# A change to a kernel

A Trainium2 kernel in Tile. Each change is traced through the code before it is run; then its result is given, and at the end why.

## The inputs

From the reference program:

~~~python
D_MODEL = 2048
BATCH = 1
SEQ = 128
DEPTH = 2
DEC_BATCH = 1
DEC_SEQ = 128
PAST_LEN = 128
GRID_W = 64
A_WIDTH = 1024
A_HEADS = 8
A_DK = A_WIDTH // A_HEADS
A_DV = A_WIDTH // A_HEADS
B_WIDTH = 1024
B_GROUPS = 4
B_CHUNK = 128
C_GROUPS = 4
SCAN_CHUNK = 64
D_FF = 5632
CONV_W = 3
N_HGRN_LAYERS = (DEPTH + 1) // 2
IN_WIDTH_0 = 5 * A_WIDTH + 2 * B_WIDTH
IN_SPLITS = (A_WIDTH, 2 * A_WIDTH, 3 * A_WIDTH, 4 * A_WIDTH, 5 * A_WIDTH, 5 * A_WIDTH + B_WIDTH)
EPS = 1e-6
kernel_name = 'hybrid_hgrn2_gmlp_fnet_convffn_diffusion_step'
_first_inputs = setup_inputs
_narrow_inputs = setup_inputs
~~~

The reference program's inputs, by name, type and shape:

~~~text
x_prompt: float32 [1, 128, 2048]
x_sample: float32 [1, 128, 2048]
state_l0_hgrn: float32 [1, 2, 8, 128, 128]
c: float32 [1, 2048]
c_ctx: float32 [2048]
mod_w_0: float32 [2048, 12288]
mod_b_0: float32 [12288]
norm1_0: float32 [2048]
w_in_0: float32 [2048, 7168]
hgrn_lb: float32 [2, 2, 1024]
hgrn_gnorm_0: float32 [128]
gmlp_vnorm_0: float32 [1024]
gmlp_ws_0: float32 [4, 128, 128]
gmlp_bs_0: float32 [4, 128]
w_out_0: float32 [2048, 2048]
norm2_0: float32 [2048]
ffn_up_0: float32 [2048, 11264]
ffn_conv_w_0: float32 [3, 11264]
ffn_conv_b_0: float32 [11264]
ffn_down_0: float32 [5632, 2048]
mod_w_1: float32 [2048, 12288]
mod_b_1: float32 [12288]
norm1_1: float32 [2048]
w_out_1: float32 [2048, 2048]
norm2_1: float32 [2048]
ffn_up_1: float32 [2048, 11264]
ffn_conv_w_1: float32 [3, 11264]
ffn_conv_b_1: float32 [11264]
ffn_down_1: float32 [5632, 2048]
final_norm: float32 [2048]
~~~

## The kernel

This version passes the check below. Parts that the changes do not touch are left out, as marked.

~~~python
from collections import deque
from contextlib import ExitStack
import numpy as np
import concourse.bass as bass
import concourse.tile as tile
from concourse import mybir
from concourse._compat import with_exitstack
# ... lines 8 to 13 stand in the diff
P = 128
D = 2048
KD = D // P
T = 256
HEADS = 8
FF = 5632
NFT = FF // P
# ... lines 21 to 33 stand in the diff
C_LB = C_MODB + 2 * 96
C_GN = C_LB + 32
C_VN = C_GN + 1
N_CST = C_VN + 8
# ... lines 38 to 52 stand in the diff
        self.units.append([ap, len(steps), None, pool, len(self.order[pool])])
        self.order[pool].append(u)
        for s in steps:
            s["u"] = u
            self.steps.append(s)
    def call(self, fn):
        self.steps.append(dict(kind="call", fn=fn))
    def run(self):
        nc = self.nc
        todo = [s for s in self.steps if s["kind"] == "main"]
        state = dict(split=0, dma=0)
# ... lines 64 to 73 stand in the diff
            self.units[s["u"]][1] -= 1
            loads()
        def split_next():
            s = todo[state["split"]]
            if s["u"] >= state["dma"]:
                return False
            raw = self.units[s["u"]][2]
            wh = self.hl_pool.tile([P, 2, 512], F32R, tag="wh", name="wh")
# ... lines 82 to 95 stand in the diff
            if s["kind"] == "call":
                s["fn"]()
            elif s["kind"] == "ahead":
                while state["split"] < done + s["n"] and split_next():
                    pass
            elif s["kind"] == "raw":
                loaded(s)
                s["fn"](self.units[s["u"]][2])
                used(s)
# ... lines 105 to 120 stand in the diff
                done += 1
# ... lines 122 to 128 stand in the diff
                f = q.popleft()
                if f is None:
                    break
                f()
    def flush(self):
        while self.bg or self.tails:
            self.some()
        self.hurry()
    def hurry(self):
        while self.soon:
            self.soon.popleft()()
    def until(self, flag):
        while flag not in self.flags:
            assert self.bg or self.tails, flag
            self.some()
    def flag(self, name, queue=None):
        (self.bg if queue is None else queue).append(lambda: self.flags.add(name))
@with_exitstack
def backbone_kernel(ctx: ExitStack, tc: tile.TileContext, a: dict):
    nc = tc.nc
    const = ctx.enter_context(tc.tile_pool(name="const", bufs=1))
    raw_pool = ctx.enter_context(tc.tile_pool(name="raw", bufs=RAW_BUFS))
    hl_pool = ctx.enter_context(tc.tile_pool(name="hl", bufs=HL_BUFS))
    tmp = ctx.enter_context(tc.tile_pool(name="tmp", bufs=2))
    acc_pool = ctx.enter_context(tc.tile_pool(name="acc", bufs=ACC_BUFS, space=PSUM))
    misc_pool = ctx.enter_context(tc.tile_pool(name="misc", bufs=MISC_BUFS, space=PSUM))
    mod_pool = ctx.enter_context(tc.tile_pool(name="modacc", bufs=1, space=PSUM))
    phase = ExitStack()
    def mod_bank():
        return mod_pool.tile([P, 512], F32, tag="modacc", name="modacc")
    def misc():
        return misc_pool.tile([P, 512], F32, tag="misc", name="misc")
    def acc():
        return acc_pool.tile([P, 512], F32, tag="acc", name="acc")
    X = const.tile([P, KD, T], F32, name="X")
    H = const.tile([P, KD, 512], F32R, name="H")
    held = {}
    late = {}
    cst = const.tile([P, N_CST], F32, name="cst")
# ... lines 168 to 180 stand in the diff
        return held["G0"][:, i]
    def vec(c, n=1):
        return cst[:, c : c + n]
    def setup():
        early = st.pools["early"]
        cond = early.tile([P, 2, KD], F32, tag="cond", name="cond", bufs=1)
        nc.sync.dma_start(out=cond, in_=a["cond"])
        nc.sync.dma_start(out=cst, in_=a["cst"])
        nc.sync.dma_start(out=ident, in_=a["ident"])
        for i in range(4):
# ... lines 191 to 198 stand in the diff
        nc.vector.tensor_max(out=top, in0=raw_lb[:, :, 0], in1=raw_lb[:, :, 1])
        for j in range(2):
            nc.vector.tensor_sub(out=lbt[:, j], in0=raw_lb[:, :, j], in1=top)
        nc.scalar.activation(out=lbt, in_=lbt, func=AF.Exp)
        nc.vector.tensor_add(out=top, in0=lbt[:, 0], in1=lbt[:, 1])
        nc.vector.reciprocal(out=top, in_=top)
        nc.vector.tensor_mul(out=lb[:, 0], in0=lbt[:, 0], in1=top)
        nc.vector.tensor_scalar(
            out=lb[:, 1], in0=lb[:, 0], scalar1=-1.0, scalar2=1.0, op0=ALU.mult, op1=ALU.add
        )
        for g in range(2):
            nc.scalar.activation(out=cs[:, :, 3 + 4 * g], in_=cond[:, g], func=AF.Silu)
        for i in range(4):
            sq = early.tile([P, 4 * T], F32, tag="xsq", name="xsq", bufs=1)
            x4 = X[:, 4 * i : 4 * i + 4].rearrange("p k t -> p (k t)")
# ... lines 214 to 223 left out
    def setup_mixers(pool):
# ... lines 225 to 228 left out
        nc.gpsimd.tensor_copy(out=t, in_=mx["cmask"])
        t = mx["zeros"] = pool.tile([P, P], F32R, tag="zeros", name="zeros")
        nc.gpsimd.tensor_scalar(out=t, in0=ident, scalar1=0.0, scalar2=None, op0=ALU.mult)
        t = mx["starts"] = pool.tile([P, T], F32, tag="starts", name="starts")
# ... lines 233 to 239 stand in the diff
            for c in range(n):
                cc = slice(c * P, (c + 1) * P)
                nc.tensor.transpose(col[:, cc], ms[:, cc], ident)
            store(col[:, : n * P].rearrange("p (c j r) -> p r c j", j=4, r=32)[:, 0:rows])
        st.soon.append(close)
    def mod_first(kt0, n):
        ps = []
        width = n * P
        per = 2048 // width
        steps = KD // per
        def store(col):
            out = mods[:, 0:2, :, kt0 : kt0 + n]
            for g in range(2):
                nc.vector.tensor_reduce(
                    out=out[:, :, g], in_=col[:, 4 * g : 4 * g + 2], op=ALU.add, axis=mybir.AxisListType.X
                )
            bias = vec(C_MODB, 32).rearrange("p (s k) -> p s k", s=2)[:, :, kt0 : kt0 + n]
            for g in range(2):
                nc.vector.tensor_tensor(out=out[:, :, g], in0=out[:, :, g], in1=bias, op=ALU.add)
        def unit(s, u):
            def fn(raw):
                if s == 0 and u == 0:
                    ps.append(mod_bank())
                for k in range(per):
                    j = k % 4
                    nc.tensor.matmul(
                        ps[0][32 * j : 32 * j + 32, :width],
                        lhsT=cs[:, per * u + k, 3 - s : 35 - s],
                        rhs=raw[:, width * k : width * (k + 1)],
                        start=(s == 0 and u == 0 and k < 4),
                        stop=(s == 1 and u == steps - 1 and k >= per - 4),
                    )
                if s == 1 and u == steps - 1:
                    mod_close(ps[0], n, 8, store)
            return fn
        i0 = kt0 * 2
        for s in range(2):
            for u in range(steps):
                yield a["mod0"][i0 + s * steps + u], [dict(kind="raw", fn=unit(s, u))]
# ... lines 279 to 352 stand in the diff
    mod_todo = deque(mod_units())
    mod_rate = [0.0, 0.0]
# ... lines 355 to 361 stand in the diff
    def share_mods():
        mod_rate[1] += mod_rate[0]
        while mod_rate[1] >= 1.0:
            mod_rate[1] -= 1.0
            put_mod()
    stat = {}
    def add_square(t):
        if t == 0:
            stat["late"] = []
        if t >= 12:
            sq = late["pool"].tile([P, T], F32, tag="sq4", name="sq4", bufs=4)
            nc.scalar.activation(out=sq, in_=X[:, t], func=AF.Square)
            stat["late"].append(sq)
            return
        sq = tmp.tile([P, T], F32, tag="sq", name="sq")
        nc.gpsimd.tensor_tensor(out=sq, in0=X[:, t], in1=X[:, t], op=ALU.mult)
        if t == 0:
            nc.gpsimd.tensor_copy(out=ssum, in_=sq)
        else:
            nc.gpsimd.tensor_tensor(out=ssum, in0=ssum, in1=sq, op=ALU.add)
    def rsqrt_mean(sums, n, width):
        v = tmp.tile([P, width], F32, tag=f"rv{width}", name="rv")
        y = tmp.tile([P, width], F32, tag=f"ry{width}", name="ry")
        r = tmp.tile([P, width], F32, tag=f"rr{width}", name="rr")
        nc.vector.tensor_scalar(
            out=v, in0=sums, scalar1=1.0 / n, scalar2=EPS, op0=ALU.mult, op1=ALU.add
# ... lines 388 to 390 left out
        nc.vector.scalar_tensor_tensor(
            out=r, in0=y, scalar=-0.5, in1=y, op0=ALU.mult, op1=ALU.mult
        )
        nc.vector.tensor_mul(out=r, in0=r, in1=v)
        nc.vector.scalar_tensor_tensor(out=r, in0=r, scalar=1.5, in1=y, op0=ALU.add, op1=ALU.mult)
        return r
    def spread(r):
        out = []
        for g in range(r.shape[1]):
            d = tmp.tile([P, P], F32, tag="rd", name="rd", bufs=4)
            nc.vector.tensor_scalar_mul(d, ones, r[:, g : g + 1])
            out.append(d)
        return out
    def across(ps, spreads):
        for g, d in enumerate(spreads):
            nc.tensor.matmul(ps[:, g * P : (g + 1) * P], lhsT=d, rhs=ident, start=True, stop=True)
    def sum_tokens(x, first, last):
        if first:
            stat["ps"] = misc()
        for g in range(2):
            nc.tensor.matmul(
# ... lines 412 to 414 left out
                start=(first and g == 0),
                stop=(last and g == 1),
                skip_group_check=True,
            )
    def norm_rows():
        d = spread(rsqrt_mean(stat["ps"][:, 0:2], D, 2))
        def rows():
            ps = misc()
            across(ps, d)
            nc.scalar.copy(out=rstd, in_=ps[:, 0:T])
        return rows
    def set_amul(gain, sec, k0=0, n=KD):
        nc.vector.scalar_tensor_tensor(
            out=amul[:, :, k0 : k0 + n],
            in0=mods[:, sec, :, k0 : k0 + n],
            scalar=1.0,
            in1=vec(gain + k0, n).unsqueeze(1).to_broadcast([P, 2, n]),
            op0=ALU.add,
            op1=ALU.mult,
        )
    def put_norm(gain, sec=None, ahead=HL_BUFS):
        rows = []
# ... lines 437 to 442 stand in the diff
                sum_tokens(x, i == 0, i == len(parts) - 1)
            rows.append(norm_rows())
        for _ in range(FILL[0]):
            put_mod()
        st.steps.append(dict(kind="ahead", n=ahead))
        st.call(sums)
# ... lines 449 to 454 stand in the diff
        nc.vector.tensor_tensor(
            out=out[:, n : 2 * n], in0=src, in1=out[:, 0:n].bitcast(F32), op=ALU.subtract
# ... lines 457 to 475 stand in the diff
        def pre(kts):
            while len(made) < min(upto, kts[0] + 6):
                make_h(len(made), shift)
                made.append(0)
        return pre
    HI, LO = slice(0, T), slice(T, 512)
    def t_products(ps, wh, wl, rhs, kts, first, last):
        for j in range(4):
            b, jj = divmod(j, 2)
            c = slice(j * P, (j + 1) * P)
            for i, kt in enumerate(kts):
                for n, (w, xs) in enumerate(((wh, HI), (wh, LO), (wl, HI))):
                    nc.tensor.matmul(
                        ps[b][:, jj * T : (jj + 1) * T],
                        lhsT=w[:, i, c],
                        rhs=rhs(kt)[:, xs],
                        start=(kt == first and n == 0 and jj == 0),
                        stop=(kt == last and n == 2 and jj == 1),
                        skip_group_check=True,
                    )
    def n_products(ps, wh, wl, rhs, kts, first, last):
        for g in range(2):
            hi, lo = slice(g * P, (g + 1) * P), slice(T + g * P, T + (g + 1) * P)
            for i, kt in enumerate(kts):
                for n, (xs, w) in enumerate(((hi, wh), (hi, wl), (lo, wh))):
                    nc.tensor.matmul(
                        ps[g][:, :],
                        lhsT=rhs(kt)[:, xs],
                        rhs=w[:, i, :],
                        start=(kt == first and n == 0),
                        stop=(kt == last and n == 2),
                    )
    def put_unit(ap, kt0, first, last, products, rhs, ps, end, pre=None):
        steps = []
        for half in range(ap.shape[-1] // 1024):
            kts = (kt0 + 2 * half, kt0 + 2 * half + 1)
            def fn(wh, wl, kts=kts):
                if kts[0] == first:
# ... lines 514 to 522 left out
    def put_group(weight, index, nk, products, rhs, end, pre=None, after=None):
        ps = []
# ... lines 525 to 531 left out
    def put_mixers():
# ... lines 533 to 535 left out
            def tile(*args, **kw):
                return held["mixers"].tile(*args, **{"bufs": 1, **kw})
# ... lines 538 to 547 left out
        def store(out, ps, spill, func, queue=st.bg, front=False):
# ... lines 549 to 560 left out
        def end_z(pair):
            def end(ps, spill=None):
# ... lines 563 to 587 left out
        def end_t(name, block, func):
            def end(ps, spill=None):
# ... lines 590 to 595 left out
        def end_v(block):
            def end(ps, spill=None):
# ... lines 598 to 610 left out
        def queue_head(pair, hh, pt):
# ... lines 612 to 616 left out
            scale = float(P) ** -0.5
# ... lines 618 to 625 left out
            def scan():
# ... lines 627 to 629 left out
                for d in range(2):
                    step = 1 if d == 0 else -1
# ... lines 632 to 639 left out
            def diffs():
                Dt, E = alloc("D", [P, 2, T]), alloc("E", [P, 2, T])
                for d in range(2):
                    b = chunks(t["B"][:, d])
                    ref, end = (31, 32)[d], (63, 0)[d]
# ... lines 645 to 662 left out
                nc.gpsimd.tensor_tensor(out=t["D"], in0=K, in1=t["D"], op=ALU.mult)
# ... lines 664 to 672 left out
            def scores():
                ps, kt = misc(), misc()
                nc.tensor.matmul(ps[:, :], lhsT=mx["zeros"], rhs=H[:, 0], start=True, stop=True)
                for g in range(2):
                    for d in range(2):
                        s = slice(g * P, (g + 1) * P)
                        nc.tensor.transpose(kt[:, part(g, d)], t["E"][:, d, s], ident)
                        for ch in range(2):
                            o0 = 64 * ch
                            e, l = (0, 32) if d == 0 else (32, 0)
                            for j0, jn, i0 in ((0, 64, l), (e, 32, e)):
                                j0, i0 = o0 + j0, o0 + i0
                                nc.tensor.matmul(
# ... lines 686 to 690 left out
                                    skip_group_check=True,
# ... lines 692 to 694 left out
            def states():
# ... lines 696 to 707 left out
                for d in range(2):
                    end = (63, 0)[d]
                    first, second = 64 * d + end, 64 * (1 - d) + end
# ... lines 711 to 729 left out
            def outputs():
                o = misc()
                for g in range(2):
# ... lines 733 to 741 left out
                    for i, (r, lhsT, rhs) in enumerate(seq):
                        nc.tensor.matmul(
# ... lines 744 to 748 left out
                            skip_group_check=True,
# ... lines 750 to 760 left out
            def squares():
                if hh == 0:
                    pt["ps"] = misc()
                for g in range(2):
                    nc.tensor.matmul(
# ... lines 766 to 770 left out
                        skip_group_check=True,
                    )
            def sums():
                pt["r"] = rsqrt_mean(pt["ps"][:, 0:4], P, 4)
                pt["d"] = spread(pt["r"])
            def rows():
# ... lines 777 to 795 left out
        def end_vb(block):
            def end(ps, spill=None):
# ... lines 798 to 816 left out
                def mix(i):
                    m = misc()
                    gi = 2 * block + i
# ... lines 820 to 850 left out
        order = []
# ... lines 852 to 857 left out
        spill = const.tile([P, N_SPILL, 2, 512], F32, tag="g0", name="spill")
        pss = [[] for _ in range(N_SPILL)]
        def to_spill(i, first):
            def end(ps):
                for b in range(2):
                    if first:
                        nc.scalar.copy(out=spill[:, i, b], in_=ps[b])
                    else:
                        nc.vector.tensor_tensor(
                            out=spill[:, i, b], in0=ps[b], in1=spill[:, i, b], op=ALU.add
                        )
            return end
        kt0 = 0
        for s, n in enumerate(CHUNKS):
            final = s == len(CHUNKS) - 1
            waiting = deque() if final else deque(mod_first(kt0 + n, CHUNKS[s + 1]))
            every = -(-len(waiting) // (N_SPILL - 2))
            if final:
                st.call(begin)
            for i in range(N_SPILL):
                products, end = order[i]
                done = (
                    (lambda ps, i=i, end=end: end(ps, spill[:, i])) if final else to_spill(i, s == 0)
# ... lines 881 to 884 left out
                put_unit(ap, kt0, kt0, kt0 + n - 1, products, hk, pss[i], done)
                for _ in range(every):
                    if waiting:
                        st.unit(*waiting.popleft(), pool="early")
                        if not waiting:
                            st.call(lambda k=kt0 + n, m=CHUNKS[s + 1]: st.soon.extend(stage_h(k, m)))
# ... lines 891 to 894 left out
        st.call(open_g0)
        for i in range(N_SPILL, len(order)):
            products, end = order[i]
            put_group(a["w_in"], 4 * i, KD, products, hk, end)
    def stage_h(kt0, n):
        out = [lambda: set_amul(C_N1[0], 1, kt0, n)]
        return out + [lambda kt=kt: make_h(kt, 0) for kt in range(kt0, kt0 + n)]
# ... lines 902 to 907 stand in the diff
                        s = slice(g * P, (g + 1) * P)
                        z = ps[j // 2][:, (j % 2) * T + g * P : (j % 2) * T + (g + 1) * P]
                        nc.vector.scalar_tensor_tensor(
                            out=X[:, t, s],
                            in0=z,
                            scalar=mods[:, sec, g, t : t + 1],
                            in1=X[:, t, s],
                            op0=ALU.mult,
                            op1=ALU.add,
# ... lines 917 to 919 left out
            put_group(
                weight,
                base + cg * (nk // 4),
                nk,
                t_products,
                rhs,
                end,
                None,
# ... lines 928 to 965 stand in the diff
        pre = pre_h(6 * layer + 3)
        for part, nt in enumerate(CUTS):
            for gi in range(nt // 2):
                def end(ps, gi=gi, tile0=tile0):
# ... lines 970 to 985 stand in the diff
                    a["up"][layer],
                    base_up,
                    KD,
                    t_products,
                    hk,
                    end,
                    pre if part == 0 and gi == 0 else None,
                )
                base_up += 4
            put_mods_through(6 * layer + 5)
            put_projection(a["down"][layer], nt, g0, 6 * layer + 5, part == 2, base_down)
            base_down += nt
            tile0 += nt
# ... lines 999 to 1005 stand in the diff
            ps = acc()
            hi, lo = slice(g * P, (g + 1) * P), slice(T + g * P, T + (g + 1) * P)
            for k in range(4):
                for m, (xs, w) in enumerate(((hi, 0), (lo, 0), (hi, 1))):
# ... lines 1010 to 1020 stand in the diff
            nc.scalar.copy(out=ab[:, 257:512], in_=ps[:, 257:512])
            nc.vector.tensor_copy(out=a3[:, 0:1], in_=ps[:, 256:257])
            nc.vector.tensor_copy(out=a3[:, 1:P], in_=ps[:, 1:P])
            return ab, a3
        def stage2(n, ab, a3):
            cg, g = divmod(n, 2)
            y = misc()
            for i, (l, r, sgn) in enumerate(
                (
                    (ab[:, 0:128], ab[:, 256:384], 1),
                    (ab[:, 128:256], ab[:, 384:512], 1),
                    (a3, ab[:, 256:384], 2),
                    (ab[:, 128:256], ab[:, 384:512], 2),
                )
            ):
                c = slice(i * P, (i + 1) * P)
                nc.tensor.matmul(y[:, c], lhsT=l, rhs=late["pos"][:, 0], start=True, stop=False)
                nc.tensor.matmul(y[:, c], lhsT=r, rhs=late["pos"][:, sgn], start=False, stop=True)
            yv = y.rearrange("p (i n) -> p i n", i=4)
            out_h = held["G0"][:, 4 * cg : 4 * cg + 4, g * P : (g + 1) * P]
            nc.scalar.copy(out=out_h, in_=yv)
            nc.vector.tensor_tensor(
                out=held["G0"][:, 4 * cg : 4 * cg + 4, T + g * P : T + (g + 1) * P],
                in0=yv,
# ... lines 1045 to 1052 stand in the diff
            for n in range(9):
                now = stage1(n) if n < 8 else None
                for kt in range(2 * n + 4, min(KD, 2 * n + 6)):
                    make_h(kt, 6)
                if prev:
# ... lines 1058 to 1063 stand in the diff
                nc.vector.scalar_tensor_tensor(
                    out=X[:, kt], in0=X[:, kt], scalar=vec(C_FIN + kt), in1=rstd, op0=ALU.mult, op1=ALU.mult
                )
            else:
                nc.scalar.mul(X[:, kt], X[:, kt], vec(C_FIN + kt))
                nc.gpsimd.tensor_tensor(out=X[:, kt], in0=X[:, kt], in1=rstd, op=ALU.mult)
            if kt % 2 == 1:
                eng = nc.sync if kt % 4 == 1 else nc.scalar
                eng.dma_start(out=a["out_y"][:, kt - 1 : kt + 1], in_=X[:, kt - 1 : kt + 1])
    early = ExitStack()
    st.pools["early"] = early.enter_context(tc.tile_pool(name="early", bufs=EARLY_BUFS))
    setup()
    for n, (ap, steps) in enumerate(mod_first(0, CHUNKS[0])):
        st.unit(ap, steps, pool=("raw", "early")[n % 2])
    st.call(lambda: (st.soon.extend(stage_h(0, CHUNKS[0])), st.hurry()))
    mod_rate[0] = 1.0
    put_mixers()
    put_mods_through(2)
    def reload_x():
        st.flush()
        phase.close()
        open_late()
        nc.scalar.dma_start(out=X, in_=a["x"])
    put_projection(a["w_out"][0], KD, g0, 2, True, after=reload_x)
    put_mods_through(4)
    put_norm(C_N2[0], 4)
    mod_rate[0] = 0.62
    put_ffn(0)
    put_mods_through(7)
    put_norm(C_N1[1], 7)
    put_fourier()
    put_mods_through(8)
    put_projection(a["w_out"][1], KD, g0, 8, True)
    put_mods_through(10)
    put_norm(C_N2[1], 10)
    mod_rate[0] = 0.34
    put_ffn(1)
    put_norm(None, ahead=0)
    st.call(finish)
    st.run()
def _host(inputs):
    x = {k: np.asarray(v) for k, v in inputs.items()}
    def per_channel(v):
        return v.reshape(-1, P).T
    def units(w, order):
        k, n = w.shape[0], len(order)
        w = w[:, order].reshape(k // 512, 4, P, n // 512, 512)
        return np.ascontiguousarray(w.transpose(3, 0, 2, 1, 4)).reshape(-1, P, 2048)
# ... lines 1112 to 1115 left out
    cst.append(per_channel(x["final_norm"]))
    cst += [per_channel(x[f"mod_b_{l}"]) for l in range(2)]
    cw = []
    for l in range(2):
        taps = np.concatenate([x[f"ffn_conv_w_{l}"], x[f"ffn_conv_b_{l}"][None]], 0)
        cw.append(taps.reshape(4, 2 * NFT, P).transpose(2, 1, 0).reshape(P, -1))
    a["cw"] = np.concatenate(cw, 1)
    cst.append(x["hgrn_lb"].reshape(2, 2, HEADS, P).transpose(3, 0, 1, 2).reshape(P, 32))
# ... lines 1124 to 1129 stand in the diff
        [x[n][0].reshape(P, KD, P).transpose(2, 1, 0) for n in ("x_prompt", "x_sample")], 2
    )
    a["s0"] = x["state_l0_hgrn"][0].transpose(1, 2, 0, 3)
    a["wsT"] = x["gmlp_ws_0"].transpose(2, 0, 1)
    a["bs"] = np.broadcast_to(x["gmlp_bs_0"][None], (P, 4, P))
    plain = np.arange(D)
# ... lines 1136 to 1143 stand in the diff
            w = x["mod_w_0"][:, D * i + c0 : D * i + c0 + n * P].reshape(-1, 16 // n, P, n * P)
            mod.append(w.transpose(0, 2, 1, 3).reshape(-1, P, 2048))
        c0 += n * P
    a["mod0"] = np.concatenate(mod, 0)
    head = np.arange(P)
    def cols(base, tiles):
        return np.concatenate([base + P * t + head for t in tiles])
    A = 1024
    order = []
    for b in range(2):
        blk = range(4 * b, 4 * b + 4)
        def z(pair):
            hs = (2 * pair, 2 * pair + 1)
            return np.concatenate([cols(A, hs), cols(2 * A, hs)])
        order += [z(2 * b), cols(0, blk), cols(3 * A, blk)]
        rest = [z(2 * b + 1), cols(4 * A, blk)]
        order += rest if b == 0 else rest[::-1]
        order += [cols(5 * A, blk), cols(6 * A, blk)]
    a["w_in"] = units(x["w_in_0"], np.concatenate(order))
    rows = np.empty(D, np.int64)
    for t in range(8):
        rows[SLOT_A[t] * P : (SLOT_A[t] + 1) * P] = P * t + head
        rows[SLOT_B[t] * P : (SLOT_B[t] + 1) * P] = A + P * t + head
    p = np.arange(P)
    m = np.concatenate([p, P + p, np.where(p == 0, 256, 512 - p), 384 - p])
    rows1 = np.concatenate([512 * cg + m for cg in range(4)])
    a["w_out"] = np.stack(
        [units(x["w_out_0"][rows], plain), units(x["w_out_1"][rows1], plain)]
    )
    ups, downs = [], []
    for l in range(2):
        order = []
        for i in range(NFT // 2):
            order += [cols(0, (2 * i, 2 * i + 1)), cols(FF, (2 * i, 2 * i + 1))]
        ups.append(units(x[f"ffn_up_{l}"], np.concatenate(order)))
        w = x[f"ffn_down_{l}"]
        cuts = np.cumsum(CUTS[:-1]) * P
        downs.append(np.concatenate([units(v, plain) for v in np.split(w, cuts)]))
# ... lines 1182 to 1184 left out
    same = (j // 64) == (i // 64)
# ... lines 1186 to 1191 left out
    dft = np.concatenate([np.cos(ang), np.sin(ang)[:, 1:256]], 1).astype(np.float32)
# ... lines 1193 to 1214 left out
~~~

## The check

Each version is built for the chip and then run in the instruction-level simulator with its race detector on. The run must end, and the outputs must be finite and agree with the reference within bounds. A version can fail by a data race, a semaphore race, a deadlock, NaN or inf, wrong values, a read of memory that it has not written, or a refusal by the build. The simulator fills memory that was never written with NaN and refuses most reads of bytes that still belong to an earlier tile. Tile gives a tile its slot at its first write; tiles of one tag take their slots in the order in which the code first writes them, while other ready work may be reordered; a deadlock over slots is found when the kernel is built.

## Change 1, to the kernel above

~~~diff
--- before.py
+++ after.py
@@ -8,6 +8,7 @@
 F32 = mybir.dt.float32
 F32R = mybir.dt.float32r
 U8 = mybir.dt.uint8
+BF16 = mybir.dt.bfloat16
 AF = mybir.ActivationFunctionType
 ALU = mybir.AluOpType
 PSUM = bass.MemoryType.PSUM
@@ -21,13 +22,17 @@
 CUTS = (16, 16, 12)
 EPS = 1e-6
 N_SPILL = 7
+C_BUFS = 4
+ROWS_POOL = "rows"
+SCALE_DVE = {0, 1}
+AFFINE_DVE = set()
 CHUNKS = (2, 2, 4, 4, 4)
 RAW_BUFS = 4
 EARLY_BUFS = 4
-HL_BUFS = 4
+HL_BUFS = 3
 ACC_BUFS = 4
 FILL = (2, 2)
-DVE_MODS = set()
+DVE_MODS = {21,22,24,26,28,30,32,34,36,38,40,42,45,47}
 MISC_BUFS = 3
 C_N1, C_N2, C_FIN = (0, 32), (16, 48), 64
 C_MODB = 80
@@ -38,15 +43,18 @@
 SLOT_B = (0, 1, 2, 3, 12, 13, 14, 15)
 SLOT_A = (4, 5, 6, 7, 8, 9, 10, 11)
 class Stream:
-    def __init__(self, nc, raw_pool, hl_pool):
-        self.nc, self.hl_pool = nc, hl_pool
+    def __init__(self, tc, raw_pool, hl_pool):
+        self.tc, self.nc, self.hl_pool = tc, tc.nc, hl_pool
+        self.last_split = None
         self.pools = {"raw": raw_pool}
-        self.order = {"raw": [], "early": []}
+        self.bufs = {"raw": RAW_BUFS, "early": EARLY_BUFS, "rows": 1}
+        self.order = {p: [] for p in self.bufs}
         self.steps = []
         self.units = []
         self.bg = deque()
         self.tails = deque()
         self.soon = deque()
+        self.slow = deque()
         self.flags = set()
     def unit(self, ap, steps, pool="raw"):
         u = len(self.units)
@@ -64,10 +72,10 @@
         def loads():
             while state["dma"] < len(self.units):
                 u = self.units[state["dma"]]
-                before = u[4] - (RAW_BUFS if u[3] == "raw" else EARLY_BUFS)
+                before = u[4] - self.bufs[u[3]]
                 if before >= 0 and self.units[self.order[u[3]][before]][1]:
                     break
-                u[2] = self.pools[u[3]].tile([P, 2048], F32, tag=u[3], name=u[3])
+                u[2] = self.pools[u[3]].tile([P, 2048], F32, tag=u[3], name=u[3], bufs=self.bufs[u[3]])
                 nc.sync.dma_start(out=u[2][:, : u[0].shape[-1]], in_=u[0])
                 state["dma"] += 1
         def used(s):
@@ -82,14 +90,14 @@
             wl = self.hl_pool.tile([P, 2, 512], F32R, tag="wl", name="wl")
             r = raw[:, s["half"] * 1024 : (s["half"] + 1) * 1024].rearrange("p (k n) -> p k n", k=2)
             nc.scalar.copy(out=wh, in_=r)
-            nc.vector.tensor_tensor(out=wl, in0=r, in1=wh.bitcast(F32), op=ALU.subtract)
+            self.last_split = nc.vector.tensor_tensor(out=wl, in0=r, in1=wh.bitcast(F32), op=ALU.subtract).ins
             s["w"] = (wh, wl)
             state["split"] += 1
             used(s)
             return True
         def loaded(s):
             while s["u"] >= state["dma"]:
-                self.soon.popleft()()
+                self.next_slow() if self.slow else self.soon.popleft()()
         done = 0
         loads()
         for s in self.steps:
@@ -105,16 +113,16 @@
             elif s["kind"] == "pieces":
                 loaded(s)
                 pieces, end = s["fn"](self.units[s["u"]][2])
-                self.soon.extend(pieces[:-1])
-                self.soon.append(lambda f=pieces[-1], s=s: (f(), used(s)))
+                self.slow.extend(pieces[:-1])
+                self.slow.append(lambda f=pieces[-1], s=s: (f(), used(s)))
                 if end:
-                    self.soon.append(end)
+                    self.slow.append(end)
             else:
                 while state["split"] < min(len(todo), done + HL_BUFS) and split_next():
                     pass
                 while "w" not in s:
                     if not split_next():
-                        self.soon.popleft()()
+                        self.next_slow() if self.slow else self.soon.popleft()()
                 if s["pre"]:
                     s["pre"]()
                 s["fn"](*s.pop("w"))
@@ -122,7 +130,18 @@
                 for _ in range(1 + (len(self.soon) > 3)):
                     if self.soon:
                         self.soon.popleft()()
+                if self.slow:
+                    self.next_slow()
                 self.some()
+    def next_slow(self):
+        with self.tc.issue_after(self.last_split):
+            self.slow.popleft()()
+    def finish_slow(self):
+        while self.slow:
+            self.next_slow()
+    def need(self, flag):
+        while flag not in self.flags and (self.slow or self.soon):
+            self.next_slow() if self.slow else self.soon.popleft()()
     def some(self):
         for q in (self.tails, self.bg):
             while q:
@@ -168,13 +187,12 @@
     mods = const.tile([P, 12, 2, KD], F32, name="mods")
     amul = const.tile([P, 2, KD], F32, name="amul")
     cs = const.tile([P, KD, 35], F32, name="cs")
-    unit = const.tile([P, 40], F32, name="unit")
     ident = const.tile([P, P], F32, name="ident")
     ones = const.tile([P, P], F32, name="ones")
     lb = const.tile([P, 2, 2, HEADS], F32, name="lb")
     ssum = const.tile([P, T], F32, name="ssum")
     rstd = const.tile([P, T], F32, name="rstd")
-    st = Stream(nc, raw_pool, hl_pool)
+    st = Stream(tc, raw_pool, hl_pool)
     def open_g0():
         held["G0"] = const.tile([P, 16, 512], F32R, tag="g0", name="G0")
     def g0(i):
@@ -191,8 +209,6 @@
             nc.sync.dma_start(out=X[:, 4 * i : 4 * i + 4], in_=a["x"][:, 4 * i : 4 * i + 4])
         nc.gpsimd.memset(cs, 0.0)
         nc.gpsimd.memset(ones, 1.0)
-        nc.gpsimd.memset(unit, 0.0)
-        nc.gpsimd.memset(unit[:, 8:9], 1.0)
         raw_lb = vec(C_LB, 32).rearrange("p (d j h) -> p d j h", d=2, j=2)
         top = early.tile([P, 2, HEADS], F32, tag="lbtop", name="top", bufs=1)
         lbt = early.tile([P, 2, 2, HEADS], F32, tag="lbt", name="lbt", bufs=1)
@@ -233,7 +249,7 @@
         nc.gpsimd.memset(t, 1.0)
         nc.gpsimd.memset(t.rearrange("p (c t) -> p c t", t=64)[:, :, 0:1], 0.0)
     def mod_close(ps, n, rows, store):
-        ms = tmp.tile([P, 512], F32, tag="ms", name="ms")
+        ms = tmp.tile([P, 512], F32, tag="ms", name="ms", bufs=1)
         nc.scalar.copy(out=ms[:, : n * P], in_=ps[:, : n * P])
         def close():
             col = misc()
@@ -279,74 +295,78 @@
     def mod_section(s):
         ps = []
         begun = set()
+        on_pe = [cg for cg in range(4) if 4 * s + cg not in DVE_MODS]
         left = [4]
-        def add(j, w, x, last=False):
-            if not ps:
-                ps.append(mod_bank())
-            nc.tensor.matmul(
-                ps[0][32 * j : 32 * j + 32, :],
-                lhsT=w,
-                rhs=x,
-                start=j not in begun,
-                stop=last,
-                skip_group_check=True,
-            )
-            begun.add(j)
-        def done():
-            left[0] -= 1
+        half = []
+        def done(n=1):
+            left[0] -= n
             if not left[0]:
-                mod_close(ps[0], 4, 8, store)
+                if half:
+                    nc.vector.tensor_tensor(out=mods[:, s], in0=mods[:, s], in1=half[0], op=ALU.add)
+                nc.vector.tensor_tensor(
+                    out=mods[:, s],
+                    in0=mods[:, s],
+                    in1=vec(C_MODB + 16 * s, 16).unsqueeze(1).to_broadcast([P, 2, KD]),
+                    op=ALU.add,
+                )
+                st.flags.add(("mods", s))
         def store(col):
-            out = mods[:, s].rearrange("p g (r c) -> p (g r) c", c=4)
-            nc.vector.tensor_reduce(out=out, in_=col, op=ALU.add, axis=mybir.AxisListType.X)
-            nc.vector.tensor_tensor(
-                out=mods[:, s],
-                in0=mods[:, s],
-                in1=vec(C_MODB + 16 * s, 16).unsqueeze(1).to_broadcast([P, 2, KD]),
-                op=ALU.add,
-            )
-        def on_pe(cg, u):
+            for cg in on_pe:
+                nc.vector.tensor_reduce(
+                    out=mods[:, s, :, 4 * cg : 4 * cg + 4],
+                    in_=col[:, cg : cg + 5 : 4],
+                    op=ALU.add,
+                    axis=mybir.AxisListType.X,
+                )
+            done(len(on_pe))
+        def products(cg, u):
             def fn(raw):
+                if not ps:
+                    ps.append(mod_bank())
+                first, last = cg == on_pe[0] and u == 0, cg == on_pe[-1] and u == 3
                 for j in range(4):
-                    w = cs[:, 4 * u + j, 3 - cg : 35 - cg]
-                    add(j, w, raw[:, 512 * j : 512 * j + 512], u == 3)
-                if u == 3:
-                    done()
+                    nc.tensor.matmul(
+                        ps[0][32 * j : 32 * j + 32, :],
+                        lhsT=cs[:, 4 * u + j, 3 - cg : 35 - cg],
+                        rhs=raw[:, 512 * j : 512 * j + 512],
+                        start=first,
+                        stop=last,
+                    )
+                if last:
+                    mod_close(ps[0], 4, 8, store)
             return fn
-        def on_dve(cg, u, acc):
-            def piece(raw, k):
-                if not acc:
-                    acc.append(tmp.tile([P, 2, 512], F32, tag="macc", name="macc", bufs=2))
-                w = raw[:, 512 * k : 512 * k + 512]
+        def sums(cg, u):
+            def row(raw, g, h):
+                if not half:
+                    half.append(tmp.tile([P, 2, KD], F32, tag="half", name="half"))
+                    nc.gpsimd.memset(half[0], 0.0)
+                k = slice(1024 * h, 1024 * h + 1024)
+                junk = late["pool"].tile([P, 1024], BF16, tag="junk", name="junk", bufs=1)
+                nc.vector.scalar_tensor_tensor(
+                    out=junk,
+                    in0=raw[:, k],
+                    scalar=1.0,
+                    in1=late["rows"][:, g, k],
+                    op0=ALU.mult,
+                    op1=ALU.mult,
+                    accum_out=(mods[:, s], half[0])[h][:, g, 4 * cg + u : 4 * cg + u + 1],
+                )
+            def two(raw, h):
                 for g in range(2):
-                    o, c = acc[0][:, g], cs[:, 4 * u + k, 3 + 4 * g : 4 + 4 * g]
-                    if u == 0 and k == 0:
-                        nc.vector.tensor_scalar_mul(o, w, c)
-                    else:
-                        nc.vector.scalar_tensor_tensor(
-                            out=o, in0=w, scalar=c, in1=o, op0=ALU.mult, op1=ALU.add
-                        )
-            def finish():
-                for g in range(2):
-                    r = 4 * g + cg
-                    add(2 * (cg % 2) + g, unit[:, 8 - r : 40 - r], acc[0][:, g], True)
-                done()
+                    row(raw, g, h)
             def fn(raw):
-                out = [lambda k=k: piece(raw, k) for k in range(4)]
-                return out, finish if u == 3 else None
+                return [lambda h=h: two(raw, h) for h in range(2)], done if u == 3 else None
             return fn
-        for cg in range(4):
-            acc = []
-            dve = 4 * s + cg in DVE_MODS
-            for u in range(4):
-                f = dict(kind="pieces", fn=on_dve(cg, u, acc)) if dve else dict(kind="raw", fn=on_pe(cg, u))
-                yield s, a["mod"][16 * (s - 2) + 4 * cg + u], f
-    def split_half(raw, h):
-        w = [late["pool"].tile([P, 2, 512], F32R, tag=t, name=t) for t in ("mh", "ml")]
-        r = raw[:, h * 1024 : (h + 1) * 1024].rearrange("p (k n) -> p k n", k=2)
-        nc.scalar.copy(out=w[0], in_=r)
-        nc.vector.tensor_tensor(out=w[1], in0=r, in1=w[0].bitcast(F32), op=ALU.subtract)
-        return w
+        pe = [(cg, u) for cg in on_pe for u in range(4)]
+        dve = [(cg, u) for cg in range(4) if cg not in on_pe for u in range(4)]
+        place = [((i + 1) / len(x), x is pe, c) for x in (pe, dve) for i, c in enumerate(x)]
+        for _, array, (cg, u) in sorted(place):
+            kind, f = ("raw", products) if array else ("pieces", sums)
+            yield s, a["mod"][16 * (s - 2) + 4 * cg + u], dict(kind=kind, fn=f(cg, u))
+    def cond_rows():
+        rows = late["rows"] = late["pool"].tile([P, 2, D], F32, tag="wide", name="rows", bufs=1)
+        nc.sync.dma_start(out=rows, in_=a["crow"].partition_broadcast(P))
+        nc.scalar.activation(out=rows, in_=rows, func=AF.Silu)
     def mod_units():
         for s in range(2, 12):
             yield from mod_section(s)
@@ -355,7 +375,7 @@
     def put_mod():
         if mod_todo:
             _, ap, step = mod_todo.popleft()
-            st.unit(ap, [step])
+            st.unit(ap, [step], pool="raw" if step["kind"] == "raw" else ROWS_POOL)
     def put_mods_through(s):
         while mod_todo and mod_todo[0][0] <= s:
             put_mod()
@@ -437,6 +457,8 @@
         def sums():
             st.flush()
             if sec is not None:
+                st.need(("mods", sec - 1))
+                st.need(("mods", sec))
                 set_amul(gain, sec)
             parts = [ssum] + stat["late"]
             for i, x in enumerate(parts):
@@ -449,6 +471,9 @@
         for _ in range(FILL[1]):
             put_mod()
         st.call(lambda: rows[0]())
+    def split_pair(out, src):
+        nc.scalar.copy(out=out[:, 0], in_=src)
+        nc.vector.tensor_tensor(out=out[:, 1], in0=src, in1=out[:, 0].bitcast(F32), op=ALU.subtract)
     def split(out, src):
         n = src.shape[-1]
         nc.scalar.copy(out=out[:, 0:n], in_=src)
@@ -457,19 +482,18 @@
         )
     def make_h(kt, shift):
         h = tmp.tile([P, T], F32, tag="h", name="h")
-        (nc.vector if kt < 2 else nc.gpsimd).tensor_tensor(
+        (nc.vector if kt in SCALE_DVE else nc.gpsimd).tensor_tensor(
             out=h, in0=X[:, kt], in1=rstd, op=ALU.mult
         )
         for g in range(2):
             s = slice(g * P, (g + 1) * P)
-            nc.vector.tensor_scalar(
-                out=h[:, s],
-                in0=h[:, s],
-                scalar1=amul[:, g, kt : kt + 1],
-                scalar2=mods[:, shift, g, kt : kt + 1],
-                op0=ALU.mult,
-                op1=ALU.add,
-            )
+            by, on = amul[:, g, kt : kt + 1], mods[:, shift, g, kt : kt + 1]
+            if kt in AFFINE_DVE:
+                nc.vector.tensor_scalar(
+                    out=h[:, s], in0=h[:, s], scalar1=by, scalar2=on, op0=ALU.mult, op1=ALU.add
+                )
+            else:
+                nc.scalar.activation(out=h[:, s], in_=h[:, s], func=AF.Identity, scale=by, bias=on)
         split(H[:, kt], h)
     def pre_h(shift, upto=KD):
         made = []
@@ -902,6 +926,7 @@
     def put_projection(weight, nk, rhs, sec, square, base=0, after=None):
         for cg in range(4):
             def end(ps, cg=cg):
+                st.need(("mods", sec))
                 for j in range(4):
                     t = 4 * cg + j
                     for g in range(2):
@@ -928,38 +953,35 @@
                 after if cg == 0 else None,
             )
     def open_late():
-        late["pool"] = ctx.enter_context(tc.tile_pool(name="late", bufs=2))
+        late["pool"] = st.pools["rows"] = ctx.enter_context(tc.tile_pool(name="late", bufs=2))
         late["cw"] = late["pool"].tile([P, 2 * 88 * 4], F32, name="cw", bufs=1)
         nc.sync.dma_start(out=late["cw"], in_=a["cw"])
         late["pos"] = late["pool"].tile([P, 3, P], F32, name="pos", bufs=1)
         nc.sync.dma_start(out=late["pos"], in_=a["pos"])
+        cond_rows()
+        late["zs"] = deque()
+        for i in range(3):
+            z = late["pool"].tile([P, 2, 260], F32, name=f"z{i}", bufs=1)
+            nc.gpsimd.memset(z, 0.0)
+            late["zs"].append(z)
     def put_ffn(layer):
         cw0 = layer * 88 * 4
         def tap(c):
             return late["cw"][:, c : c + 1]
         def conv(z, ft):
-            c = late["pool"].tile([P, T], F32, tag="c", name="c", bufs=5)
+            c = late["pool"].tile([P, 260], F32, tag="c", name="c", bufs=C_BUFS)
             w = cw0 + 4 * ft
-            nc.scalar.activation(out=c, in_=z, func=AF.Identity, scale=tap(w + 1), bias=tap(w + 3))
-            views = [
-                (c[:, 0:P], z[:, 0:P], P),
-                (
-                    c[:, P:T].rearrange("p (r t) -> p r t", r=2),
-                    z[:, P:T].rearrange("p (r t) -> p r t", r=2),
-                    64,
-                ),
-            ]
-            for co, zi, n in views:
-                for i, to, of in ((0, slice(1, n), slice(0, n - 1)), (2, slice(0, n - 1), slice(1, n))):
-                    nc.vector.scalar_tensor_tensor(
-                        out=co[..., to],
-                        in0=zi[..., of],
-                        scalar=tap(w + i),
-                        in1=co[..., to],
-                        op0=ALU.mult,
-                        op1=ALU.add,
-                    )
+            o = c[:, 0:258]
+            nc.scalar.activation(
+                out=o, in_=z[:, 1:259], func=AF.Identity, scale=tap(w + 1), bias=tap(w + 3)
+            )
+            for i in (0, 2):
+                nc.vector.scalar_tensor_tensor(
+                    out=o, in0=z[:, i : i + 258], scalar=tap(w + i), in1=o, op0=ALU.mult, op1=ALU.add
+                )
             return c
+        def rows_of(x, first):
+            return x[:, first : first + 130].rearrange("p (r t) -> p r t", t=65)[:, :, 0:64]
         base_up = 0
         base_down = 0
         tile0 = 0
@@ -970,16 +992,31 @@
                     st.flush()
                     zs, cv = [], {}
                     for b in range(2):
-                        z = late["pool"].tile([P, 2, T], F32, tag="z", name="z", bufs=3)
-                        nc.scalar.copy(out=z.rearrange("p j t -> p (j t)"), in_=ps[b])
+                        z = late["zs"][0]
+                        late["zs"].rotate(-1)
+                        y = ps[b].rearrange("p (j t) -> p j t", j=2)
+                        nc.scalar.copy(out=z[:, :, 1:129], in_=y[:, :, 0:P])
+                        for j in range(2):
+                            nc.scalar.copy(
+                                out=rows_of(z[:, j], 130), in_=y[:, j, P:T].rearrange("p (r t) -> p r t", r=2)
+                            )
                         zs += [z[:, 0], z[:, 1]]
                     def task(j):
                         cv[j] = conv(zs[j], tile0 + 2 * gi + j % 2 + (NFT if j >= 2 else 0))
                     def gate(j):
-                        sg = late["pool"].tile([P, T], F32, tag="sg", name="sg", bufs=2)
-                        nc.scalar.activation(out=sg, in_=cv[j], func=AF.Silu)
-                        nc.gpsimd.tensor_tensor(out=sg, in0=sg, in1=cv[j + 2], op=ALU.mult)
-                        split(g0(2 * gi + j), sg)
+                        sg = late["pool"].tile([P, 260], F32, tag="sg", name="sg", bufs=2)
+                        y = late["pool"].tile([P, T], F32, tag="y", name="y", bufs=2)
+                        nc.scalar.activation(out=sg[:, 0:258], in_=cv[j][:, 0:258], func=AF.Silu)
+                        nc.gpsimd.tensor_tensor(
+                            out=y[:, 0:P], in0=sg[:, 0:P], in1=cv[j + 2][:, 0:P], op=ALU.mult
+                        )
+                        nc.gpsimd.tensor_tensor(
+                            out=y[:, P:T].rearrange("p (r t) -> p r t", r=2),
+                            in0=rows_of(sg, 129),
+                            in1=rows_of(cv[j + 2], 129),
+                            op=ALU.mult,
+                        )
+                        split(g0(2 * gi + j), y)
                     for f, j in ((task, 0), (task, 2), (gate, 0), (task, 1), (task, 3), (gate, 1)):
                         st.bg.extend((lambda f=f, j=j: f(j), None))
                 put_group(
@@ -999,7 +1036,9 @@
     def put_fourier():
         d = []
         def dft(raw):
-            d.extend(split_half(raw, h) for h in range(2))
+            d.append(late["pool"].tile([P, 2, 4, 512], F32R, tag="wide", name="dft", bufs=1))
+            split_pair(d[0], raw.rearrange("p (k n) -> p k n", k=4))
+        st.call(st.finish_slow)
         st.unit(a["dft"], [dict(kind="raw", fn=dft)])
         def stage1(n):
             cg, g = divmod(n, 2)
@@ -1010,11 +1049,11 @@
                     nc.tensor.matmul(
                         ps[:, :],
                         lhsT=H[:, 4 * cg + k, xs],
-                        rhs=d[k // 2][w][:, k % 2],
+                        rhs=d[0][:, w, k],
                         start=(k == 0 and m == 0),
                         stop=(k == 3 and m == 2),
                     )
-            ab = late["pool"].tile([P, 512], F32, tag="z", name="ab", bufs=3)
+            ab = abs_[n % 4]
             a3 = late["pool"].tile([P, P], F32, tag="a3", name="a3")
             nc.scalar.copy(out=ab[:, 0:256], in_=ps[:, 0:256])
             nc.gpsimd.memset(ab[:, 256:257], 0.0)
@@ -1045,8 +1084,11 @@
                 in1=out_h.bitcast(F32),
                 op=ALU.subtract,
             )
+        abs_ = []
         def fn():
             st.flush()
+            four = late["pool"].tile([P, 4, 512], F32, tag="rows", name="ab", bufs=1)
+            abs_.extend(four[:, i] for i in range(4))
             prev = None
             for kt in range(4):
                 make_h(kt, 6)
@@ -1058,6 +1100,7 @@
                     stage2(n - 1, *prev)
                 prev = now
         st.call(fn)
+        st.call(cond_rows)
     def finish():
         for kt in range(KD):
             if kt % 3 < 2:
@@ -1124,6 +1167,7 @@
     cst.append(x["hgrn_gnorm_0"].reshape(P, 1))
     cst.append(per_channel(x["gmlp_vnorm_0"]))
     a["cond"] = np.stack([per_channel(x["c_ctx"]), per_channel(x["c"][0])], 1)
+    a["crow"] = np.concatenate([x["c_ctx"], x["c"][0]])[None]
     a["cst"] = np.concatenate(cst, 1)
     assert a["cst"].shape == (P, N_CST)
     a["x"] = np.concatenate(
@@ -1136,8 +1180,12 @@
     mod = []
     for l in range(2):
         w = x[f"mod_w_{l}"]
-        mod += [units(w[:, D * i : D * (i + 1)], plain) for i in range(6)]
-    a["mod"] = np.concatenate(mod[2:], 0)
+        for i in range(6):
+            for cg in range(4):
+                v = w[:, D * i + 512 * cg : D * i + 512 * cg + 512]
+                rows = 4 * (6 * l + i) + cg in DVE_MODS
+                mod.append(v.T.reshape(4, P, D) if rows else units(v, np.arange(512)))
+    a["mod"] = np.concatenate(mod[8:], 0)
     mod, c0 = [], 0
     for n in CHUNKS:
         for i in range(2):
~~~

### Trace

1. The diff in order.
- Constants: `HL_BUFS` 4 to 3. `DVE_MODS` gets 14 column groups, 21 to 47.
- `Stream`: a third pool name "rows" with 1 buffer, a `slow` queue, `last_split`, `next_slow`, `finish_slow`, `need`.
- `loads`: `bufs` per pool. `unit` const removed. `ms` has 1 buffer.
- `mod_section`: array groups share one bank. Vector groups use `accum_out` into `mods` and `half`, with `junk` as output.
- `cond_rows`: tile tag "wide". `put_mod`: vector units go to pool "rows".
- `make_h`: affine moves to ScalarE. `put_projection` and `put_norm` call `need`.
- `open_late`: three fixed padded z tiles. Conv and gate on padded rows.
- Fourier: `dft` tile tag "wide", `ab` views of a tile with tag "rows", `cond_rows` again after.
- Host: `crow`, and transposed mod units.

2. Array side of `mod_section`. For s=5, groups 21 and 22 are cg 1 and 2, so `on_pe` = [0, 3]. The first unit (0,0) sets `start` for each j, and each j writes its own 32-partition quadrant, so the four starts clear four different quadrants. `lhsT=cs[:, ..., 3 - cg : 35 - cg]` puts columns 3 and 7 at rows cg and cg+4, and other rows add zeros. `sorted(place)` keeps each list ascending, so (3,3) is last and closes the bank. `col[:, cg : cg + 5 : 4]` at cg=3 takes rows 3 and 7. Shape [P,2,4,4] reduces to [P,2,4], matching `mods[:, s, :, 12:16]`. Sound.

3. Vector side. The host unit u is `v.T.reshape(4, P, D)`, channel 128u+p, which is column 4cg+u of `mods`. Half h=0 goes to `mods`, h=1 to `half`, which `memset` zeroed, so unused columns add 0. `done` counts one per vector group and `len(on_pe)` at the close: 4 in all. For sections 2 to 4 `half` stays empty. Values hold.

4. Who provides `st.pools["rows"]` before the first rows unit? Sections 2 to 4 are 48 array units. Section 5 is the first with vector groups. With rate 1.0, `put_group` calls cover 28 units of w_in and 16 of w_out, 44 in all if each unit shares once; the sharing lines are left out. `put_mods_through(4)` then makes it at least 48. `reload_x` runs around the first w_out group, so `open_late` precedes. This stays probable, not certain.

5. Padded conv. z columns 1..128, 130..193 and 195..258 are data; 0, 129, 194, 259 are zero from `memset` and never overwritten. `o` index i reads z columns i, i+1, i+2. Gate reads 0..127, then `rows_of(sg, 129)`: 129..192 and 194..257, all within the written 0:258. Three z tiles rotate, and ordering on reuse is by tracked accesses. In gate order (task 0, 2, gate 0, task 1, 3, gate 1) two `c` tiles are live at a time, of 4. Good.

6. `crow` is [1, 4096] and the destination is [P, 2, 2048]. Counts match, 4096 per partition. Whether the broadcast view with another factorisation is accepted is not shown; a small build risk. The source repeats over partitions, which a DMA source in DRAM may do.

7. Tag "rows", one slot: held by streamed units and by `four` in the Fourier `fn`. Is it free of streamed units when `four` is first written? `st.call(st.finish_slow)` drains pieces of the units before. But the final piece calls `used(s)`, which calls `loads()`. That loop checks only `before = u[4] - self.bufs[u[3]]`, so the next rows unit is loaded as soon as the previous rows unit has no steps left, provided no earlier raw unit blocks. Nothing stops it at the Fourier boundary.

8. Which units follow `dft`? Suppose one share per unit. After `put_norm(C_N2[0], 4)`: at least 48+4 = 52. FFN 0 has 22*4 + 11*4 = 132 weight units, 132*0.62 = 81.84, so 81 mod units with 0.84 left: at least 133. `put_norm(C_N1[1], 7)` adds 4: at least 137. Taken as 137, the next mod unit is index 137, section 10, position 9; sections alternate rows, raw because ties sort False first, so position 9 is raw and 10 is rows. On that count the first w_out[1] share gives 1.46 and emits unit 137, the second gives 1.08 and emits 138, rows. The order is dft, W0, 137, W1, 138, give or take one place if the share precedes the weight. Raw units up to 138: dft, W0, 137, W1 = 4 = `RAW_BUFS`. So 138 is loaded, at the latest after the `dft` step calls `used`.

9. Suppose instead one share per group. Far fewer units are shared, so `put_mods_through(7)` decides: section 8 begins in the fill, 4 units, and `put_mods_through(8)` emits position 4, a rows unit, directly after dft. It too is loaded before `fn`. Both readings place a later rows tile, with its `dma_start`, ahead of `four`.

10. Follow the slot. The DMA first-writes the rows tile R. Then `four = ...tile(..., tag="rows", bufs=1)` is first written by `nc.scalar.copy(out=ab[:, 0:256], ...)` in `stage1(0)`. It must wait for the release of R, which needs R's readers: the `row` pieces of that unit, traced only at its step after `fn`. Those read `late["rows"]`, by then the tile from the second `cond_rows`, tag "wide", bufs 1. That tile waits for the `dft` tile, read by all of `stage1` to n=7. Those matmuls need `acc()` banks, 4 buffers: n=4 needs the bank of one of n=0 to 3 evacuated, and each of those evacuations writes `four`. The cycle is: four, R's readers, second wide tile, dft release, stage1(4), evacuation of stage1(0) to (3), four. Reordering of ready work cannot open it, as every edge is data or slot.

11. Could R be consumed earlier? Pieces enter `slow` only at R's own step, after both calls. `finish_slow` cannot touch it. No.

12. Remaining places. `need` drains `slow` and `soon`, whose section steps precede the norm by `put_mods_through`. `junk` is BF16 in SBUF on VectorE, fp32 sums go to `accum_out`. `split_pair` on [P,4,512] matches `d[0][:, w, k]`. `HL_BUFS` 3 only shortens the lookahead. `next_slow` edges run from an already traced split to later work, so no cycle from them alone.

13. Weighing: the slot cycle over tag "rows" is structural and found at build time. Lesser risks are the broadcast shape in step 6 and space in the late pool, whose total cannot be formed. The forecast is a deadlock over slots between the prefetched rows unit and `four`.

Verdict before the run: it deadlocks (chance of passing: 14 in 100).

### Result

The version deadlocked.

~~~text
DeadlockException: Deadlock detected!
Tile wh_15914 (needed by I-15916, InstTensorCopy from kernel.py::92) is waiting for a slot of tag 'wh' (without tag= or offset=, a tile's tag is its name) of pool 'hl' (bufs=3); all of that tag's slots are held by wh_15874, wh_15878, wh_15884.
Tile ab_15534 (needed by I-15574, InstMemset from kernel.py::1059) is waiting for a slot of tag 'rows' of pool 'late' (bufs=1); all of that tag's slots are held by rows_15523.
Tile rows_15871 (needed by I-15872, InstDMACopy from kernel.py::368) is waiting for a slot of tag 'wide' of pool 'late' (bufs=1); all of that tag's slots are held by dft_15529.
Tile raw_16014 (needed by I-16015, InstDMACopy from kernel.py::79) is waiting for a slot of tag 'raw' (without tag= or offset=, a tile's tag is its name) of pool 'raw' (bufs=4); all of that tag's slots are held by raw_15525, raw_15532, raw_15882, raw_16008.
Tile acc_15716 (needed by I-15717, InstMatmult from kernel.py::1049) is waiting for a slot of tag 'acc' (without tag= or offset=, a tile's tag is its name) of pool 'acc' (bufs=4); all of that tag's slots are held by acc_15559, acc_15590, acc_15632, acc_15674.
If the tiles on a line above must be live at the same time, raise bufs= for their tag or give some of them another tag.
  line 1256, in kernel: with tile.TileContext(nc) as tc:
~~~

## Trying a fix

Steps 7 to 11 found this. In the message, `rows_15523` is the prefetched unit and `ab_15534` is `four`; `rows_15871` and `acc_15716` are the second wide tile and `stage1(4)`. The repair must make `loads` count `four` as that slot's holder until `fn` ends.

~~~diff
--- before.py
+++ after.py
@@ -77,5 +77,6 @@
                     break
                 u[2] = self.pools[u[3]].tile([P, 2048], F32, tag=u[3], name=u[3], bufs=self.bufs[u[3]])
-                nc.sync.dma_start(out=u[2][:, : u[0].shape[-1]], in_=u[0])
+                if u[0] is not None:
+                    nc.sync.dma_start(out=u[2][:, : u[0].shape[-1]], in_=u[0])
                 state["dma"] += 1
         def used(s):
@@ -1086,8 +1087,7 @@
             )
         abs_ = []
-        def fn():
+        def fn(four):
             st.flush()
-            four = late["pool"].tile([P, 4, 512], F32, tag="rows", name="ab", bufs=1)
-            abs_.extend(four[:, i] for i in range(4))
+            abs_.extend(four[:, 512 * i : 512 * i + 512] for i in range(4))
             prev = None
             for kt in range(4):
@@ -1100,5 +1100,5 @@
                     stage2(n - 1, *prev)
                 prev = now
-        st.call(fn)
+        st.unit(None, [dict(kind="raw", fn=fn)], pool="rows")
         st.call(cond_rows)
     def finish():
~~~

The Fourier buffer becomes a unit of pool "rows" without a load, so the next rows unit is loaded only after `fn` has traced every access to it. `finish_slow` retires the previous rows unit, so `loaded` should not find empty queues. No space is added. Weight units behind a held rows unit load later, but none is needed inside `fn`. The remaining risk is a second fault, such as wrong values or a race, that the deadlock hid. Chance of passing: 77 in 100.

The patched version passed the check.

The run confirms that no slot cycle is left and the values agree; the patched version was not run on a chip. It cures the fault and keeps the shared slot. It gives up prefetching the next rows unit, and the raw units behind it, while `fn` is traced. The cause's "must make `loads` count" is too strong: a separate tag for `four` would also break the circle, if the space for it is there.

## Why change 1 failed

The rule is that a slot is given at first write, in code order within a tag, as the statement of the check says, and held until every access to its tile is done. Before the change `ab` used tag "z" with 3 buffers, which no streamed unit shared, and every unit of `mod_section` used pool "raw". No prefetched tile could therefore stand ahead of the evacuation in `stage1`.

On a chip. The build stops while the instructions are being ordered, so no program exists and nothing reaches a chip.

On a chip. The build stops while the instructions are being ordered, so no program exists and nothing reaches a chip.

The trace in hindsight. Steps 7, 10 and 11 decided it, and the printed waits bear them out. Step 8's order as written, "dft, W0, 137, W1, 138", likely does not hold: rows_15523 is numbered before raw_15525, and both before dft_15529. Counting from dft, a fifth raw unit could not load before dft was read, so at most three raw units, dft among them, preceded the rows unit. An order with the rows unit right after W0 (dft, W0, rows, W1, raw) fits these numbers. Step 9's placing, a rows unit directly after dft, likely fails too: the next rows unit of section 8, at position 6, would leave only one raw unit between them, yet both raw_15525 and raw_15532 were loaded after rows_15523. Both steps rested on left-out sharing lines. Step 10 says `four` "is first written by" the scalar copy. That is code order, but the instruction found waiting is I-15574, an InstMemset. The pass of the patched version, which leaves these lines as they were, settles step 4's doubt about `st.pools["rows"]`, step 6's about the broadcast and step 13's about space in the late pool.

To carry over. When a scratch tile is put under the tag of a prefetched stream, check whether prefetched tiles can take all slots of the tag first (with one buffer, one tile is enough) for units whose readers come after the scratch's last use, and follow what those readers wait for.
